# A change to a kernel

A Trainium2 kernel in raw Bass. Each change is traced through the code before it is run; then its result is given, and at the end why.

## The inputs

From the reference program:

~~~python
D_MODEL = 2048
BATCH = 1
SEQ = 128
DEPTH = 1
DEC_BATCH = 1
DEC_SEQ = 256
PAST_LEN = 128
GRID_W = 64
N_HEADS = 16
N_KV_HEADS = 4
HEAD_DIM = D_MODEL // N_HEADS
Q_WIDTH = N_HEADS * HEAD_DIM
KV_WIDTH = N_KV_HEADS * HEAD_DIM
HY_WIDTH = D_MODEL // 2
HY_SHORT_K = 3
HY_EMB_DIM = 33
HY_FILTER_HIDDEN = 64
HY_FAST_DECAY = 0.3
HY_SLOW_DECAY = 1.5
HY_DECAY_TARGET = 1e-2
N_BRANCH = 2
IN_WIDTH = Q_WIDTH + 2 * KV_WIDTH + 3 * HY_WIDTH + N_BRANCH * D_MODEL
N_EXPERTS = 16
EXPERT_FF = D_MODEL // 2
CAPACITY_FACTOR = 2
Q_BLOCK = 128
ROPE_THETA = 10000.0
NORM_EPS = 1e-6
kernel_name = 'hybrid_diffusion_attn_hyena_ec_step'
~~~

The reference program's inputs, by name, type and shape:

~~~text
x_prompt: float32 [1, 128, 2048]
x_sample: float32 [1, 256, 2048]
cache_k_ctx: float32 [1, 1, 128, 4, 128]
cache_v_ctx: float32 [1, 1, 128, 4, 128]
c: float32 [1, 2048]
c_ctx: float32 [2048]
w_ada: float32 [1, 2048, 12288]
b_ada: float32 [1, 12288]
g_pre_mix: float32 [1, 2048]
g_post_mix: float32 [1, 2048]
g_pre_ffn: float32 [1, 2048]
g_post_ffn: float32 [1, 2048]
w_in: float32 [1, 2048, 10240]
q_norm_g: float32 [1, 128]
k_norm_g: float32 [1, 128]
w_attn_o: float32 [1, 2048, 2048]
hy_conv_w: float32 [1, 3, 3072]
hy_conv_b: float32 [1, 3072]
hy_f1_w: float32 [1, 33, 64]
hy_f1_b: float32 [1, 64]
hy_sin_freq: float32 [1, 64]
hy_f2_w: float32 [1, 64, 64]
hy_f2_b: float32 [1, 64]
hy_f3_w: float32 [1, 64, 2048]
hy_skip: float32 [1, 1024]
w_hy_o: float32 [1, 1024, 2048]
w_out: float32 [1, 2048, 2048]
w_router: float32 [1, 2048, 16]
w_exp_gate: float32 [1, 16, 2048, 1024]
w_exp_up: float32 [1, 16, 2048, 1024]
w_exp_down: float32 [1, 16, 1024, 2048]
~~~

## The kernel

This version passes the check below. Parts that the changes do not touch are left out, as marked.

~~~python
from contextlib import ExitStack
import math
import numpy as np
import concourse.bass as bass
from concourse import mybir
F32 = mybir.dt.float32
ALU = mybir.AluOpType
ACT = mybir.ActivationFunctionType
AX_X = mybir.AxisListType.X
ds = bass.ds
P = 128
D = 2048
KT = D // P
NC_ = 512
HK = 8
TC, TL = 128, 256
T = TC + TL
MT = T // P
SEG = ((0, TC), (TC, T))
NH, NKV, HD = 16, 4, 128
# ... lines 21 to 25 left out
NE = 16
FF = D // 2
CAPC, CAPL = 2 * TC // NE, 2 * TL // NE
SLOTS = CAPC + CAPL
# ... lines 30 to 40 left out
PIECES, RELEASES = 24, 21
# ... lines 42 to 50 left out
def build(nc, x_prompt, x_sample, cache_k, cache_v, cols, w_ada, w_in, qk_g, w_attn_o, f1_w, f_vec, f2_w,
# ... lines 52 to 54 left out
    with ctx:
        def sb(name, n):
            return ctx.enter_context(nc.sbuf_tensor(name, [P, n], F32))
        def sem(name):
            return ctx.enter_context(nc.semaphore(name))
        def view(t, off, *dims):
            n = int(np.prod(dims))
            v = t[:, off:off + n]
            if len(dims) == 1:
                return v
            names = "abcd"[:len(dims)]
            return v.rearrange(f"p ({' '.join(names)}) -> p {' '.join(names)}",
                               **{k: d for k, d in zip(names[1:], dims[1:])})
        ring_t = sb("ring", 4 * HK * NC_)
        RA, RB, RC = sb("RA", MT * D), sb("RB", MT * D), sb("RC", MT * D)
# ... lines 70 to 79 stand in the diff
        sel16 = KC[:, N_COLS + T_SEL16:N_COLS + T_SEL16 + 16]
        slot_no = KC[:, N_COLS + T_SLOT:N_COLS + T_SLOT + 32]
        mod = view(MODS, 0, 96, 2)
        amp = view(MODS, 192, 2, KT, 2)
        gout = view(MODS, 256, 2, KT, 2)
        spec = view(RA, 0, 3, 2, HYW)
        kT = view(RA, 0, NKV, T + PAST)
        prob, probT = view(RA, 2048, 2 * 384 + TC), view(RA, 2944, 896)
# ... lines 88 to 94 stand in the diff
        dft_t = view(RC, 3072, 2560)
        fwd_l, fwd_c = view(RC, 3072, 2, 2, TL), view(RC, 4096, 2, TC)
# ... lines 97 to 103 stand in the diff
        f3 = view(RE, 9216, HYW)
        f1 = view(RE, 10240, P)
        f2 = view(RE, 10368, P)
        zf = view(RE, 11264, T)
        fv = view(RE, 11776, 3)
        hyT = view(RE, 0, 3 * HYT, T)
        first_a, first_b = view(RC, 0, 6, NC_), view(RF, 0, 2, NC_)
# ... lines 111 to 130 left out
        selL = view(RF, 2048, 2, NE, CAPL)
        x_cur = view(RF, 0, KT, SLOTS)
        s_cur = view(RF, 768, T)
# ... lines 134 to 148 left out
        selC = view(RG, 512, NE, CAPC)
        sel1L, sel1C = view(RG, 768, 2, NE1 * CAPL), view(RG, 768 + 2 * NE1 * CAPL, NE1 * CAPC)
        sel2C = view(KC, 0, NE2 * CAPC)
        wk, cum = view(RG, 1280, T), view(RG, 1664, T)
        act_s, h_s = view(RF, 1536, NC_), view(RG, 0, 2, NC_)
        ss = view(SM, 0, 12)
        neghalf = view(SM, 124, 12)
        rstd = view(SM, 24, 12)
        rstd3 = view(SM, 24, MT, 4)
        mx = view(SM, 36, 2, 3)
# ... lines 159 to 168 stand in the diff
        B_T, B_TR1 = (0, 1, 6, 7), (4, 5, 7)
        B_DOWN = ((2, 3), (0, 1), (2, 3), (0, 1))
        A0, A1 = (3, 5), (4, 0)
        def bank(b, n=512, off=0, p0=0, p1=P):
            return PS[p0:p1, b, off:off + n]
        landed = [sem(f"landed{j}") for j in range(4)]
        blocks_used = sem("blocks_used")
# ... lines 176 to 182 stand in the diff
                             "cache_in", "xres_in", "wr_in"))
        first_in, third_in, ada8_in, ada8_hi, hT_ready = (
            sem(n) for n in ("first_in", "third_in", "ada8_in", "ada8_hi", "hT_ready"))
        out_done = sem("out_done")
        cond_ready, rows_copied, cols_done = sem("cond_ready"), sem("rows_copied"), sem("cols_done")
        sumsq1, ms1, rstd1, xn1, xn1_a = (sem(n) for n in ("sumsq1", "ms1", "rstd1", "xn1", "xn1_a"))
        tr1, tr1_v, tr1_a, f_rev0 = sem("tr1"), sem("tr1_v"), sem("tr1_a"), sem("f_rev0")
        f_mm, f_arg, f_sin, f_taps, f_tapmm = (sem(n) for n in ("f_mm", "f_arg", "f_sin", "f_taps", "f_tapmm"))
        f_sumdiff, f_dft, f_spec_a, f_spec_v = (sem(n) for n in ("f_sumdiff", "f_dft", "f_spec_a", "f_spec_v"))
        mod1_read, conv_free, conv_mid = sem("mod1_read"), sem("conv_free"), sem("conv_mid")
        u_ready, u_tr, u_cp, u_dft, z_ready, z_inv, yh_done = (
            sem(n) for n in ("u_ready", "u_tr", "u_cp", "u_dft", "z_ready", "z_inv", "yh_done"))
        qkv_raw, q_ms, q_rstd, qk_done, v_done, rope_done = (
            sem(n) for n in ("qkv_raw", "q_ms", "q_rstd", "qk_done", "v_done", "rope_done"))
        at_trk, at_kT, at_trq, at_qT, at_s, at_max, at_exp, at_norm, at_trp, at_pa, at_pb, at_o, at_oc = (
            sem(n) for n in ("at_trk", "at_kT", "at_trq", "at_qT", "at_s", "at_max", "at_exp", "at_norm",
                             "at_trp", "at_pa", "at_pb", "at_o", "at_oc"))
        mod2_read, mod3_read = sem("mod2_read"), sem("mod3_read")
        one_ready, ada_used, acc_ready = sem("one_ready"), sem("ada_used"), sem("acc_ready")
        wo_mul, ms2, rstd2, diag_ready, g_bc, g_used = (
            sem(n) for n in ("wo_mul", "ms2", "rstd2", "diag_ready", "g_bc", "g_used"))
        wr_zero, wr_split, b_mm, b_copied = (sem(n) for n in ("wr_zero", "wr_split", "b_mm", "b_copied"))
        res_ready, sumsq3, sumsq_r, ms3, rstd3s, tr2, tr2_v, tr2_a = (
            sem(n) for n in ("res_ready", "sumsq3", "sumsq_r", "ms3", "rstd3s", "tr2", "tr2_v", "tr2_a"))
        lg_mm, lg_cp, lg_nat, lg_sub, lg_exp, aff_ready, aff_tr, v_ready, v_tr, sel_ready, sel2_ready = (
# ... lines 208 to 215 stand in the diff
        y_half = sem("y_half")
        sumsq4, ms4, rstd4, diag2_ready, g2_bc, g2_used, y_ready = (
            sem(n) for n in ("sumsq4", "ms4", "rstd4", "diag2_ready", "g2_bc", "g2_used", "y_ready"))
# ... lines 219 to 228 left out
        def by_pe(n):
            return sum(not from_ada(i) for i in range(n + 1))
        def by_dve(n):
            return sum(from_ada(i) for i in range(n + 1))
# ... lines 233 to 238 stand in the diff
            return w[:, c * NC_ + s * 2 * P:c * NC_ + (s + 1) * 2 * P].rearrange("(k p) n -> p k n", p=P)
        blk = ctx.enter_context(nc.Block())
        @blk.sync
        def _(sp):
            def turn(b, parts):
                for j, (w, h, c) in enumerate(parts):
                    if b is not None:
# ... lines 246 to 321 left out
            def gate_piece(w, e, i):
                return w[ds(e * D + i * 2 * P, 2 * P), :].rearrange("(p k) n -> p (k n)", k=2)
            def down_piece(e, k):
                return w_down[ds(e * FF + k * P, P), :]
# ... lines 326 to 336 stand in the diff
                    elif q < 22:
# ... lines 338 to 349 stand in the diff
                for q in range(2 * PIECES):
                    if q < 7:
                        sp.wait_ge(piece_used, base + (q - 6))
                    elif q == 7:
                        sp.wait_ge(down_done, 2 * e)
                    elif q < 22:
                        sp.wait_ge(piece_used, base + (q - q % 2 - 6))
                    elif q < 24:
                        sp.wait_ge(gu_done, 2 * e + 2)
                    elif q < 38:
                        sp.wait_ge(piece_used, base + 14 + (q - q % 2 - 22))
                    elif q < 40:
                        sp.wait_ge(gu_done, 2 * e + 4)
                    elif q % 2 == 0:
                        sp.wait_ge(piece_used, base + 28 + ((q - 40) // 2 + 1))
                    else:
                        sp.wait_ge(down_done, 2 * e + ((q - 40) // 2 + 1))
                    slot = pieces[:, q % 8, :]
                    if q < 32:
                        sp.dma_start(slot, gate_piece(w_up if q % 2 else w_gate, e + q // 16, q % 16 // 2))\
                            .then_inc(piece_in[q % 8], 16)
# ... lines 371 to 378 stand in the diff
                sp.wait_ge(y_ready, m + 1)
                dst = y_prompt if m == 0 else y_sample[(m - 1) * P:m * P, :]
# ... lines 381 to 383 left out
        def _(pe):
            mm, trp = nc.tensor.matmul, nc.tensor.transpose
# ... lines 386 to 392 left out
            def ada_cols(c, which, n):
                pe.wait_ge(rows_copied, n + 1)
                src = rowbuf if which == 0 else tmp
# ... lines 396 to 573 left out
            def keys(g, b):
                for m in range(4):
                    src = kcN[:, g * HD:(g + 1) * HD] if m == 3 else kN[:, m, g * HD:(g + 1) * HD]
# ... lines 577 to 758 left out
            for q in range(4):
                for h in range(2):
                    n = N_WO + 2 * q + h
                    block_in(n)
                    for m in range(MT):
                        if h == 0 and q >= 2:
                            pe.wait_ge(sumsq3, 3 * (q - 2) + m + 1)
                            pe.wait_ge(wo_mul, 3 * (q - 2) + m + 1)
# ... lines 767 to 779 left out
            pe.wait_ge(lg_cp, 1)
            for m in range(MT):
# ... lines 782 to 793 stand in the diff
                    pe.wait_ge(gat_lv, k - 1)
                    pe.wait_ge(gat_ca, k - 1)
                b, kk, n = 4 + k % 2, paired(k), NE1 * CAPL
                for t in range(2):
                    mm(bank(b, n), res[:, 1 + t, kk], sel1L[:, t, :], start=t == 0, stop=t == 1)
                mm(bank(2 + k % 2, NE1 * CAPC), res[:, 0, kk], sel1C, start=True, stop=True).then_inc(gat, 1)
# ... lines 800 to 808 stand in the diff
                b, kk, n = 6 + k % 2, paired(k), NE2 * CAPL
                for t in range(2):
                    mm(bank(b, n), res[:, 1 + t, kk], selL[:, t, NE1:NE, :], start=t == 0, stop=t == 1)
                mm(bank(b, NE2 * CAPC, n), res[:, 0, kk], sel2C, start=True, stop=True).then_inc(gat2, 1)
# ... lines 813 to 826 stand in the diff
                for u in range(2):
                    n = 2 * t + u
# ... lines 829 to 842 stand in the diff
                    pe.wait_ge(sc_st, pair + 1)
                if gates:
                    pe.wait_ge(e_yc, 2 * e)
                for i in range(KT // 2):
                    landing(2 * i)
                    landing(2 * i + 1)
                    for k in range(2):
                        kk = 2 * i + k
                        if first:
# ... lines 852 to 854 left out
                            pe.wait_ge(gat_ca, kk + 1)
                        for n in range(2):
# ... lines 857 to 863 stand in the diff
                    if i < KT // 2 - 1:
                        last.then_inc(piece_used, 2)
                    if i % 2 == 1:
                        beside(i // 2)
# ... lines 868 to 880 stand in the diff
                    for j in range(4):
                        o, src, i_ = bank(2 + n, SLOTS, j * SLOTS), h_s[0:SLOTS, n, j * P:(j + 1) * P], \
                            ident[0:SLOTS, 0:SLOTS]
                        last = mm(o, src, i_, start=True, stop=True) if j == 0 else trp(o, src, i_)
# ... lines 885 to 889 left out
                for k in range(HK):
                    landing(16 + k)
# ... lines 892 to 917 stand in the diff
                        q = 16 * d + 2 * i
                        landing(q)
                        landing(q + 1)
                        for k in range(2):
                            kk = 2 * i + k
                            for n in range(2):
                                for u in range(2):
                                    last = mm(bank(n, p0=64 * u, p1=64 * u + SLOTS), x_cur[:, kk, :],
                                              pieces[:, (q + u) % 8, k * FF + n * NC_:k * FF + (n + 1) * NC_],
                                              start=kk == 0, stop=kk == KT - 1)
                                if kk == KT - 1:
                                    last.then_inc(gu_done, 1)
                        if i < KT // 2 - 1:
                            last.then_inc(piece_used, 2)
                        if i % 2 == 1:
                            beside(i // 2)
                def hidden_columns(d, n, b):
                    pe.wait_ge(e_h, (e + d) * 2 + (n + 1))
                    for j in range(4):
                        o, src, i_ = bank(b + n, SLOTS, j * SLOTS), h_s[0:SLOTS, n, j * P:(j + 1) * P], \
# ... lines 938 to 940 left out
                def last_scatter(c):
# ... lines 942 to 944 left out
                    for m in range(MT):
                        n = MT * c + m
                        if n >= 4:
                            pe.wait_ge(e_acc, pair * 12 + 3 + (n - 3))
                        mm(bank(4 + n % 4), s_cur[0:64 + SLOTS, m * P:(m + 1) * P], ye[0:64 + SLOTS, c, :],
                           start=True, stop=True).then_inc(e_sc, 1)
                def down_part(c, d, r):
# ... lines 952 to 959 left out
                    if r == 1:
                        last.then_inc(down_done, 1)
                    elif c < 2:
                        last.then_inc(piece_used, 1)
                pe.wait_ge(sc_st, pair)
                gate_up(0, lambda t: scatter(pair - 1, t // MT, t % MT, t))
                scatter(pair - 1, 1, 1, 4)
# ... lines 967 to 983 stand in the diff
                            pe.wait_ge(e_yc, 2 * e + 2 * (c - 2) + (d + 1))
                        down_part(c, d, 0)
# ... lines 986 to 991 left out
        def _(act):
            A = nc.scalar.activation
            act.dma_start(col, cols).then_inc(small_in, 16)
            act.dma_start(KC[:, N_COLS:N_COLS + N_TABS], tabs).then_inc(small_in, 16)
            def squares(m):
                A(sq_scr, xn[:, m, :], ACT.Square, accum_out=ss[:, m:m + 1]).then_inc(sumsq1, 1)
# ... lines 998 to 1001 left out
            A(arg, arg, ACT.Sin).then_inc(f_sin, 1)
# ... lines 1003 to 1006 left out
            A(arg, arg, ACT.Sin).then_inc(f_sin, 1)
            act.wait_ge(rstd1, 1)
            A(xn[:, 0, :], xn[:, 0, :], ACT.Copy, scale=rstd[:, 0:1]).then_inc(xn1_a, 1)
# ... lines 1010 to 1109 left out
            def exponentials(h):
                act.wait_ge(at_max, h + 1)
                for t, (lo, hi) in enumerate(((0, 384), (384, 768), (768, 896))):
                    src = (bank(B_S[0], 384), bank(B_S[1], 384), bank(B_S[0], TC, 384))[t]
# ... lines 1114 to 1143 left out
            def row_squares(m):
                act.wait_ge(res_ready, 4 * m + 4)
                A(sq_scr, res[:, m, :], ACT.Square, accum_out=ss_r[:, m:m + 1]).then_inc(sumsq_r, 1)
                act.drain()
            def columns_copy(m, parts):
                for c in range(parts):
                    act.wait_ge(tr2, 4 * m + c + 1)
                    A(hT[:, 4 * c:4 * c + 4, m * P:(m + 1) * P], bank(B_T[c]).rearrange("p (k t) -> p k t", k=4),
                      ACT.Copy).then_inc(tr2_a, 1)
# ... lines 1153 to 1165 left out
                        columns_copy(m - 1, 4)
            columns_copy(2, 2)
            row_squares(2)
# ... lines 1169 to 1175 stand in the diff
                  bank(2 + k % 2, NE1 * CAPC).rearrange("p (e s) -> p e s", e=NE1),
                  ACT.Identity, bias=mod[:, SHIFT2 * KT + k, 0:1], scale=amp[:, 1, k, 0:1]).then_inc(gat_ca, 1)
            def gathered_rest(k):
                act.wait_ge(gat2, k + 1)
                A(xeT[:, NE1:NE, k, 0:CAPL], bank(6 + k % 2, NE2 * CAPL).rearrange("p (e s) -> p e s", e=NE2),
                  ACT.Identity, bias=mod[:, SHIFT2 * KT + k, 1:2], scale=amp[:, 1, k, 1:2])
# ... lines 1182 to 1193 stand in the diff
                for n in range(2):
                    act.wait_ge(gu_done, e * 2 + (n + 1))
# ... lines 1196 to 1204 stand in the diff
                for i in range(2):
                    act.wait_ge(down_done, e * 2 + (i + 1))
                    for u in range(2):
                        last = A(ye[64 * odd:64 * odd + SLOTS, 2 * i + u, :],
                                 bank(2 + i, p0=64 * u, p1=64 * u + SLOTS), ACT.Copy)
                    last.then_inc(e_yc, 1)
# ... lines 1211 to 1226 stand in the diff
                            act.wait_ge(e_h, 2 * (e + d) + n)
                        A(act_s[0:SLOTS, :], bank(n, p1=SLOTS), ACT.Silu).then_inc(e_silu, 1)
                def outputs(c, d):
                    act.wait_ge(down_done, 2 * e + 2 * c + (d + 1))
                    for u in range(1 if c == 3 and d == 1 else 2):
                        last = A(ye[64 * d:64 * d + SLOTS, c, u * 2 * P:(u + 1) * 2 * P],
                                 bank(B_DOWN[c][d], 2 * P, p0=64 * u, p1=64 * u + SLOTS), ACT.Copy)
                    last.then_inc(e_yc, 1)
                def squares(c):
                    for m in range(MT):
                        act.wait_ge(e_acc, 3 + 12 * (NE // 2 - 1) + MT * c + m + 1)
# ... lines 1238 to 1248 left out
        def _(pool):
            g_ = nc.gpsimd
            g_.memset(condS[:, :, :], 0.0).then_inc(cond_ready, 1)
            g_.memset(halves, 0.0)
            pool.drain()
            for c in range(2):
                g_.memset(halves[64 * c:64 * c + 64, c:c + 1], 1.0).then_inc(one_ready, 1)
# ... lines 1256 to 1263 left out
            g_.memset(arg[HF:P, 0:2 * TC:TC], 0.0).then_inc(f_rev0, 1)
            pool.drain()
            inv_root(ms1, 1, MT, rstd1)
            with pool.Fori(0, 5) as i:
                pool.wait_ge(q_ms, i + 1)
                g_.tensor_tensor(rstd, ss, neghalf, ALU.pow).then_inc(q_rstd, 1)
            pool.wait_ge(mod3_read, 1)
            g_.memset(wr[:, :, :], 0.0)
            g_.memset(ones, 1.0).then_inc(wr_zero, 1)
# ... lines 1273 to 1275 left out
                               w_router.rearrange("(c p j) e -> p c j e", p=P, j=2)[:, :, j, :]).then_inc(wr_in, 16)
            for m in range(MT):
                pool.wait_ge(ms2, m + 1)
# ... lines 1279 to 1316 stand in the diff
                                 ALU.pow).then_inc(rstd4, 1)
        @blk.vector
        def _(dve):
            V = nc.vector
            ts_, tt, stt = V.tensor_scalar, V.tensor_tensor, V.scalar_tensor_tensor
            def mean_square(sem_in, n_in, cols_, width, done):
                dve.wait_ge(sem_in, n_in)
                ts_(ss[:, 0:cols_], ss[:, 0:cols_], 1.0 / width, EPS, ALU.mult, ALU.add).then_inc(done, 1)
            def sine_argument(src_bank, bias, n):
# ... lines 1326 to 1336 left out
                ts_(a, a, PI_IN, -PI_IN, ALU.min, ALU.max).then_inc(f_arg, 1)
# ... lines 1338 to 1342 left out
            for m in range(1, MT):
                ts_(xn[:, m, :], xn[:, m, :], rstd[:, m:m + 1], None, ALU.mult).then_inc(xn1, 1)
# ... lines 1345 to 1365 left out
            def modulate_a(i):
                dve.wait_ge(cols_done, 2 * i + 2)
                for part in (SHIFT1, SCALE1):
                    lo = part * KT + 4 * i
# ... lines 1370 to 1506 left out
            def qk_rotate(i, m):
# ... lines 1508 to 1516 left out
                other = rot[:, m - 1, 1, :].unsqueeze(1).to_broadcast([P, 4, HD])
# ... lines 1518 to 1650 left out
            for c in range(2):
                V.tensor_reduce(wr_sum[:, c * NE:(c + 1) * NE], wr_shift[:, c, :, :].rearrange("p k e -> p e k"),
                                AX_X, ALU.add).then_inc(wr_split, 1)
            def residual(m):
                V.tensor_reduce(smx[:, m:m + 1], ss[:, 4 * m:4 * m + 4], AX_X, ALU.add)
                dve.drain()
                ts_(smx[:, m:m + 1], smx[:, m:m + 1], 0.25 / D, EPS, ALU.mult, ALU.add).then_inc(ms2, 1)
                dve.wait_ge(rstd2, m + 1)
                for c in range(4):
                    cs = slice(c * NC_, (c + 1) * NC_)
                    stt(out=res[:, m, cs], in0=mix[:, m, cs], scalar=rstd[:, m:m + 1], in1=res[:, m, cs],
                        op0=ALU.mult, op1=ALU.add).then_inc(res_ready, 1)
            dve.wait_ge(b_mm, 1)
            V.tensor_copy(b_row[:, :, :], bank(6, 2 * NE).rearrange("p (c e) -> p c e", c=2)).then_inc(b_copied, 1)
# ... lines 1665 to 1670 left out
            for c in range(2, 4):
                dve.wait_ge(tr2, 8 + c + 1)
                V.tensor_copy(hT[:, 4 * c:4 * c + 4, 2 * P:3 * P], bank(B_T[c]).rearrange("p (k t) -> p k t", k=4))\
# ... lines 1674 to 1721 stand in the diff
                ts_(to_c, selC[:, e0:e1, :].rearrange("p e s -> p (e s)"), rstd_r[:, 0:1], None, ALU.mult).then_inc(ready, 1)
                for t in range(2):
                    ts_(to_l(t), selL[:, t, e0:e1, :].rearrange("p e s -> p (e s)"), rstd_r[:, 1 + t:2 + t], None,
                        ALU.mult).then_inc(ready, 1)
            selection(0, NE1)
            normalised(0, NE1, sel1C, lambda t: sel1L[:, t, :], sel_ready)
            def gated(m):
# ... lines 1729 to 1735 stand in the diff
                ts_(xeT[:, 0:NE1, k, 0:CAPL], bank(4 + k % 2, NE1 * CAPL).rearrange("p (e s) -> p e s", e=NE1),
                    amp[:, 1, k, 1:2], mod[:, SHIFT2 * KT + k, 1:2], ALU.mult, ALU.add).then_inc(gat_lv, 1)
                if k == 1:
                    selection(NE1, NE)
                    dve.wait_ge(selg_zero, 1)
# ... lines 1741 to 1744 left out
            def accumulate(pair, i, m, t):
                for u in range(2):
                    n = 2 * t + u
                    q = slice((2 * i + u) * NC_, (2 * i + u + 1) * NC_)
                    dve.wait_ge(e_sc, pair * 12 + (n + 1))
                    tt(facc[:, m, q], facc[:, m, q], bank(4 + n % 3), ALU.add).then_inc(e_acc, 1)
            def products(e, n):
                dve.wait_ge(e_silu, e * 2 + (n + 1))
                tt(h_s[0:SLOTS, n, :], act_s[0:SLOTS, :], bank(n, p0=64, p1=64 + SLOTS), ALU.mult).then_inc(e_h, 1)
# ... lines 1754 to 1757 left out
            def gates(n):
                gate_rows(1, g2_rows, 2, diag2_ready, g2_bc, g2_used, n, n + 2)
            def expert(e, pair=None, with_gates=False):
                for t in range(4):
                    if pair is not None:
                        accumulate(pair, t // MT, t % MT, t)
                    if with_gates:
                        if t == 0:
                            dve.wait_ge(wr_zero, 2)
                        gates(2 * t)
                products(e, 0)
                products(e, 1)
                products_to_columns(e, 0)
                products_to_columns(e, 1)
# ... lines 1772 to 1781 stand in the diff
            with dve.Fori(2, NE // 2 - 2) as p:
                expert(p * 2, pair=p - 1)
                expert(p * 2 + 1)
            expert(NE - 4, pair=NE // 2 - 3)
            expert(NE - 3, with_gates=True)
            expert(NE - 2, pair=NE // 2 - 2)
# ... lines 1788 to 1793 left out
            def last_sum(c, m):
                n, cs = MT * c + m, slice(c * NC_, (c + 1) * NC_)
                dve.wait_ge(e_sc, 12 * (NE // 2 - 1) + n + 1)
                tt(facc[:, m, cs], facc[:, m, cs], bank(4 + n % 4), ALU.add).then_inc(e_acc, 1)
                dve.drain()
                tt(f_g[:, m, cs], facc[:, m, cs], g2_rows[:, min(m, 1), cs], ALU.mult)
            def mean_root(m):
# ... lines 1801 to 1803 left out
                ts_(smx[:, m:m + 1], smx[:, m:m + 1], 1.0 / D, EPS, ALU.mult, ALU.add).then_inc(ms4, 1)
            def finish(m):
                dve.wait_ge(rstd4, m + 1)
                stt(out=res[:, m, :], in0=f_g[:, m, :], scalar=rstd[:, m:m + 1], in1=res[:, m, :],
                    op0=ALU.mult, op1=ALU.add).then_inc(y_ready, 1)
# ... lines 1809 to 1823 left out
def tables():
# ... lines 1825 to 1842 left out
    def positions(L):
# ... lines 1844 to 1849 left out
        lo, hi = math.log(1e-2) / 1.5, math.log(1e-2) / 0.3
# ... lines 1851 to 1906 left out
~~~

## The check

Each version is built for the chip and then run in the instruction-level simulator with its race detector on. The run must end, and the outputs must be finite and agree with the reference within bounds. A version can fail by a data race, a semaphore race, a deadlock, NaN or inf, wrong values, a read of memory that it has not written, or a refusal by the build. The simulator fills memory that was never written with NaN and refuses most reads of bytes that still belong to an earlier tile.

## Change 1, to the kernel above

~~~diff
--- before.py
+++ after.py
@@ -70,10 +70,12 @@
         RE, RF, RG = sb("RE", 2 * MT * D), sb("RF", 3072), sb("RG", 2048)
         KC = sb("KC", N_COLS + N_TABS)
         MODS = sb("MODS", 192 + 64 + 64)
-        SM = sb("SM", 136)
+        SM = sb("SM", 184)
         ring = view(ring_t, 0, 4, HK, NC_)
         wide = view(ring_t, 0, 4, KT, 2 * P)
         pieces = view(ring_t, 0, 8, 2 * FF)
+        homes = [pieces[:, j, :] for j in range(8)] + [view(RC, j * 2 * FF, 2 * FF) for j in range(3)] + \
+            [view(RE, j, 2 * FF) for j in (8192, 10240, 6144)]
         col = KC[:, 0:N_COLS]
         ident = KC[:, N_COLS + T_ID:N_COLS + T_ID + P]
         sel2 = KC[:, N_COLS + T_SEL2:N_COLS + T_SEL2 + 2]
@@ -88,7 +90,7 @@
         qT = view(RA, 3840, T)
         res = view(RA, 0, MT, D)
         hT = view(RB, 0, KT, T)
-        scat = view(RB, 0, NE // 2, T)
+        selG = view(RB, 0, MT, NE // 2, P)
         ye = view(RB, 3072, 4, NC_)
         xn = view(RC, 0, MT, D)
         Z = view(RC, 0, 3, 2, NC_)
@@ -97,7 +99,6 @@
         inv_l, inv_c = view(RC, 4352, 2, 2, TL), view(RC, 5376, 2, TC)
         rope_t = view(RC, 5632, 2, 2, HD)
         mixT = view(RC, 0, KT, T)
-        selG = view(RC, 0, MT, NE // 2, P)
         facc = view(RC, 0, MT, D)
         hN = view(RE, 0, MT, D)
         dec = view(RE, 6144, MT, HYW)
@@ -159,10 +160,10 @@
         nb = view(SM, 42, 2, 3)
         rs = view(SM, 48, 2, 3)
         ri = view(SM, 54, 2, 3)
-        aff = view(SM, 60, MT, NE)
-        vsel = view(SM, 0, MT, NE)
-        smx = view(SM, 108, MT)
-        m8 = view(SM, 112, 8)
+        AT = (1, 0, 2)
+        aff, vsel = view(SM, 56, 4, NE), view(SM, 136, MT, NE)
+        smx = view(SM, 20, MT)
+        m8 = view(SM, 12, 8)
         rstd_r, ss_r = view(SM, 48, MT), view(SM, 51, MT)
         PS = ctx.enter_context(nc.psum_tensor("PS", [P, 8, 512], F32))
         F0, F1, B_Q, B_S, B_P, B_O = 3, 4, 5, (0, 1), (2, 7), 6
@@ -176,7 +177,7 @@
         hy_tile, qkv_tile, gate_tile, proj_tile, wo_tile = (
             sem(n) for n in ("hy_tile", "qkv_tile", "gate_tile", "proj_tile", "wo_tile"))
         gate_read, mixed = sem("gate_read"), sem("mixed")
-        piece_in = [sem(f"piece_in{j}") for j in range(8)]
+        piece_in = [sem(f"piece_in{j}") for j in range(11)]
         piece_used, gu_done, down_done = sem("piece_used"), sem("gu_done"), sem("down_done")
         small_in, x_in, xs_in, filt_in, f3_in, dec_in, dft_in, inv_in, qk_in, cache_in, xres_in, wr_in = (
             sem(n) for n in ("small_in", "x_in", "xs_in", "filt_in", "f3_in", "dec_in", "dft_in", "inv_in", "qk_in",
@@ -208,8 +209,7 @@
             sem(n) for n in ("lg_mm", "lg_cp", "lg_nat", "lg_sub", "lg_exp", "aff_ready", "aff_tr",
                              "v_ready", "v_tr", "sel_ready", "sel2_ready"))
         gat, gat_lv, gat_ca, gat2, gat2_a = (sem(n) for n in ("gat", "gat_lv", "gat_ca", "gat2", "gat2_a"))
-        selg_zero, ye_zero, sg_ready, sg_tr, sg_cp = (
-            sem(n) for n in ("selg_zero", "ye_zero", "sg_ready", "sg_tr", "sg_cp"))
+        selg_zero, ye_zero, sg_ready, sg_tr = (sem(n) for n in ("selg_zero", "ye_zero", "sg_ready", "sg_tr"))
         facc_zero, xe_st, sc_st, e_silu, e_h, e_htr, e_hT, e_yc, e_sc, e_acc = (
             sem(n) for n in ("facc_zero", "xe_st", "sc_st", "e_silu", "e_h", "e_htr", "e_hT", "e_yc", "e_sc",
                              "e_acc"))
@@ -233,6 +233,25 @@
         def qkv_at(i):
             return N_QKV + 2 * i + 2 * max(0, i - 4)
         QKV_ORDER = (4, 5, 0, 1, 2, 3)
+        SHRUNK = (6, 7, 11, 12, 13, 0, 1, 2, 3, 4, 5)
+        def home_of(e, q):
+            if e < 2:
+                return (e * PIECES + q) % 14
+            return SHRUNK[q % 11] if e == 2 else q % 8
+        def sem_of(home):
+            return home if home < 8 else 8 + (home - 8) // 2
+        def loads_of(e, q):
+            mine = [g for g in range(3 * PIECES) if sem_of(home_of(*divmod(g, PIECES))) == sem_of(home_of(e, q))]
+            if e >= 3:
+                return len(mine) + q // 8 + 1
+            g = e * PIECES + q
+            other = [h for h in mine if home_of(*divmod(h, PIECES)) != home_of(e, q) and g < h < g + 3]
+            return sum(h <= max([g] + other) for h in mine)
+        def behind(e, q):
+            g = e * PIECES + q
+            for d in range(g - 1, -1, -1):
+                if home_of(*divmod(d, PIECES)) == home_of(e, q):
+                    return divmod(d, PIECES)
         def block(w, h, c):
             return w[h * HK * P:(h + 1) * HK * P, ds(c * NC_, NC_)].rearrange("(k p) n -> p k n", p=P)
         def columns_of(w, c, s):
@@ -326,11 +345,38 @@
             def down_quarter(e, c, r):
                 rows = e * FF + r * NC_
                 return w_down[rows:rows + NC_, c * NC_:(c + 1) * NC_].rearrange("(k p) n -> p k n", p=P)
-            def expert(e, first=False):
+            def piece_free(e, q):
+                if q < 14:
+                    sp.wait_ge(piece_used, e * RELEASES + 2 * (q // 2 + 1))
+                elif q < 16:
+                    sp.wait_ge(gu_done, 2 * e + 2)
+                elif q < 23:
+                    sp.wait_ge(piece_used, e * RELEASES + 14 + (q - 15))
+                else:
+                    sp.wait_ge(down_done, 2 * e + 2)
+            def load_piece(e, q, home):
+                if q < 16:
+                    sp.dma_start(homes[home], gate_piece(w_up if q % 2 else w_gate, e, q // 2)).then_inc(piece_in[sem_of(home)], 16)
+                else:
+                    sp.dma_start(homes[home], down_piece(e, q - 16)).then_inc(piece_in[sem_of(home)], 16)
+            def first_expert():
                 for q in range(PIECES):
-                    if first and q < 8:
+                    if q < 8:
                         sp.wait_ge(blocks_used, by_pe(N_EX - 4 + q // 2))
-                    elif q < 7:
+                    elif q == 11:
+                        sp.wait_ge(wo_mul, 4 * MT)
+                    elif q == 13:
+                        sp.wait_ge(lg_sub, 1)
+                    elif q >= 14:
+                        piece_free(*behind(0, q))
+                    load_piece(0, q, home_of(0, q))
+            def early_expert(e):
+                for q in range(PIECES):
+                    piece_free(*behind(e, q))
+                    load_piece(e, q, home_of(e, q))
+            def expert(e):
+                for q in range(PIECES):
+                    if q < 7:
                         sp.wait_ge(piece_used, e * RELEASES + (q - 6))
                     elif q == 7:
                         sp.wait_ge(down_done, e * 2)
@@ -338,12 +384,7 @@
                         sp.wait_ge(piece_used, e * RELEASES + (q - q % 2 - 6))
                     else:
                         sp.wait_ge(gu_done, e * 2 + 2)
-                    slot = pieces[:, q % 8, :]
-                    if q < 16:
-                        sp.dma_start(slot, gate_piece(w_up if q % 2 else w_gate, e, q // 2))\
-                            .then_inc(piece_in[q % 8], 16)
-                    else:
-                        sp.dma_start(slot, down_piece(e, q - 16)).then_inc(piece_in[q % 8], 16)
+                    load_piece(e, q, q % 8)
             def last_two():
                 e = NE - 2
                 base = e * RELEASES
@@ -371,8 +412,10 @@
                     else:
                         sp.dma_start(slot.rearrange("p (k n) -> p k n", k=4),
                                      down_quarter(e + q % 4 // 2, (q - 32) // 4, q % 2)).then_inc(piece_in[q % 8], 16)
-            expert(0, first=True)
-            with sp.Fori(1, NE - 2) as e:
+            first_expert()
+            early_expert(1)
+            early_expert(2)
+            with sp.Fori(3, NE - 2) as e:
                 expert(e)
             last_two()
             for m in range(MT):
@@ -782,12 +825,12 @@
                 last = mm(bank(3, NE, m * NE), lgr[:, m * P:(m + 1) * P], sel16, start=True, stop=True)
             last.then_inc(lg_nat, 1)
             pe.wait_ge(aff_ready, 1)
-            for m in range(MT):
-                last = trp(bank(4, P, m * P, p1=NE), aff[:, m, :], ident)
+            for t in range(2):
+                last = trp(bank(4, P, t * P, p1=2 * NE), aff[:, 2 * t:2 * t + 2, :].rearrange("p a e -> p (a e)"), ident)
             last.then_inc(aff_tr, 1)
             pe.wait_ge(v_ready, 1)
-            for m in range(MT):
-                last = trp(bank(5, NE, m * NE), cum[0:NE, m * P:(m + 1) * P], ident[0:NE, 0:NE])
+            for t in range(2):
+                last = trp(bank(5, 2 * NE, t * 2 * NE), cum[0:2 * NE, t * P:(t + 1) * P], ident[0:2 * NE, 0:2 * NE])
             last.then_inc(v_tr, 1)
             def gather(k):
                 if k >= 2:
@@ -800,9 +843,9 @@
             def gather_rest(k):
                 if k == 0:
                     pe.wait_ge(sel2_ready, 3)
-                    pe.wait_ge(sg_cp, 2 * MT)
+                    pe.wait_ge(e_acc, 3 + 12)
                 elif k == 8:
-                    pe.wait_ge(e_acc, 3 + 12)
+                    pe.wait_ge(e_acc, 3 + 24)
                     pe.wait_ge(gat2_a, k - 1)
                 elif k > 1:
                     pe.wait_ge(gat2_a, k - 1)
@@ -813,14 +856,11 @@
             pe.wait_ge(sel_ready, 3)
             gather(0)
             gather(1)
-            def scatter_matrices(t):
-                for n in (2 * t, 2 * t + 1):
-                    pe.wait_ge(sg_ready, t + 1)
-                    if n >= 4:
-                        pe.wait_ge(sg_cp, n - 3)
-                    for j in range(4):
-                        last = trp(bank(4 + n % 4, P, j * P), selG[:, t, n % 2 * 4 + j, :], ident)
-                    last.then_inc(sg_tr, 1)
+            def scatter_matrix(p):
+                pe.wait_ge(e_acc, p * 12 + 3)
+                for m in range(MT):
+                    last = trp(bank(4, P, m * P), selG[:, m, ds(p, 1), :].rearrange("x o s -> x (o s)"), ident)
+                last.then_inc(sg_tr, 1)
             def scatter(pair, i, m, t):
                 if m == 0:
                     pe.wait_ge(e_yc, pair * 4 + (i + 3))
@@ -829,14 +869,15 @@
                     pe.wait_ge(e_acc, pair * 12 + (n + 1))
                     mm(bank(4 + n % 3), s_cur[0:64 + SLOTS, m * P:(m + 1) * P],
                        ye[0:64 + SLOTS, 2 * i + u, :], start=True, stop=True).then_inc(e_sc, 1)
-            def expert(e, pair=None, first=False, rest=None, gates=False):
+            def expert(e, pair=None, turn=None, at=3, rest=None, gates=False):
+                first = at == 0
                 def beside(t):
                     if pair is not None:
                         scatter(pair, t // MT, t % MT, t)
                     if gates and t < 4:
                         broadcast_gates(2 * t, 2, ones2, diag2_ready, g2_bc, g2_used)
                 def landing(q):
-                    pe.wait_ge(piece_in[q % 8], e * 48 + 16 * (q // 8 + 1))
+                    pe.wait_ge(piece_in[sem_of(home_of(at, q))], (e - at) * 48 + 16 * loads_of(at, q))
                 if not first:
                     pe.wait_ge(xe_st, e)
                 if pair is not None:
@@ -857,7 +898,7 @@
                             for u in range(2):
                                 last = mm(bank(n, p0=64 * u, p1=64 * u + SLOTS),
                                           xeT[:, 0, kk, :] if first else x_cur[:, kk, :],
-                                          pieces[:, (2 * i + u) % 8, k * FF + n * NC_:k * FF + (n + 1) * NC_],
+                                          homes[home_of(at, 2 * i + u)][:, k * FF + n * NC_:k * FF + (n + 1) * NC_],
                                           start=kk == 0, stop=kk == KT - 1)
                             if kk == KT - 1:
                                 last.then_inc(gu_done, 1)
@@ -868,13 +909,13 @@
                     if rest is not None and i < 5:
                         gather_rest(rest + i)
                 def between(j):
-                    if first:
-                        scatter_matrices(j)
                     if rest is not None:
                         gather_rest(rest + 5 + j)
                 if gates:
                     pe.wait_ge(g2_used, 8)
                 beside(4)
+                if turn is not None:
+                    scatter_matrix(turn)
                 between(0)
                 for n in range(2):
                     pe.wait_ge(e_h, e * 2 + (n + 1))
@@ -892,26 +933,29 @@
                     for i in range(2):
                         for u in range(2):
                             last = mm(bank(2 + i, p0=64 * u, p1=64 * u + SLOTS), hTe[:, k, :],
-                                      pieces[:, k, (2 * i + u) * NC_:(2 * i + u + 1) * NC_],
+                                      homes[home_of(at, 16 + k)][:, (2 * i + u) * NC_:(2 * i + u + 1) * NC_],
                                       start=k == 0, stop=k == HK - 1)
                         if k == HK - 1:
                             last.then_inc(down_done, 1)
                     if k < HK - 1:
                         last.then_inc(piece_used, 1)
-            expert(0, first=True)
-            expert(1, rest=0)
-            expert(2, pair=0)
-            expert(3, rest=8)
+            expert(0, at=0)
+            pe.wait_ge(sg_ready, MT)
+            expert(1, at=1, turn=0)
+            expert(2, at=2, pair=0)
+            expert(3, turn=1, rest=0)
+            expert(4, pair=1)
+            expert(5, turn=2, rest=8)
             pe.wait_ge(gat2_a, KT)
-            with pe.Fori(2, NE // 2 - 2) as p:
+            with pe.Fori(3, NE // 2 - 2) as p:
                 expert(p * 2, pair=p - 1)
-                expert(p * 2 + 1)
+                expert(p * 2 + 1, turn=p)
             expert(NE - 4, pair=NE // 2 - 3)
-            expert(NE - 3, gates=True)
+            expert(NE - 3, turn=NE // 2 - 2, gates=True)
             def last_two():
                 e, pair = NE - 2, NE // 2 - 1
                 def landing(q):
-                    pe.wait_ge(piece_in[q % 8], e * 48 + 16 * (q // 8 + 1))
+                    pe.wait_ge(piece_in[q % 8], (e - 3) * 48 + 16 * (loads_of(3, 0) + q // 8))
                 def gate_up(d, beside):
                     pe.wait_ge(xe_st, e + d)
                     for i in range(KT // 2):
@@ -967,17 +1011,16 @@
                 hidden_columns(0, 0, 2)
                 hidden_columns(0, 1, 2)
                 scatter(pair - 1, 1, 2, 5)
-                gate_up(1, lambda t: None)
+                gate_up(1, lambda t: scatter_matrix(pair) if t == 1 else None)
                 pe.wait_ge(e_hT, 2 * e + 2)
                 down_part(0, 0, 0)
                 down_part(0, 0, 1)
-                pe.wait_ge(e_acc, pair * 12 + 3)
+                pe.wait_ge(sc_st, pair + 1)
                 hidden_columns(1, 0, 4)
                 hidden_columns(1, 1, 4)
                 pe.wait_ge(e_hT, 2 * e + 4)
                 down_part(0, 1, 0)
                 down_part(0, 1, 1)
-                pe.wait_ge(sc_st, pair + 1)
                 for c in range(1, 4):
                     for d in range(2):
                         if c > 1:
@@ -1169,7 +1212,7 @@
             act.wait_ge(lg_mm, MT)
             A(lgr, bank(2, T), ACT.Copy).then_inc(lg_cp, 1)
             act.wait_ge(lg_sub, 1)
-            A(aff[:, :, :], aff[:, :, :], ACT.Exp).then_inc(lg_exp, 1)
+            A(aff[:, 0:MT, :], aff[:, 0:MT, :], ACT.Exp).then_inc(lg_exp, 1)
             def gathered(k):
                 act.wait_ge(gat, k + 1)
                 A(xeT[:, 0:NE1, k, CAPL:SLOTS],
@@ -1182,12 +1225,10 @@
                 A(xeT[:, NE1:NE, k, CAPL:SLOTS],
                   bank(6 + k % 2, NE2 * CAPC, NE2 * CAPL).rearrange("p (e s) -> p e s", e=NE2),
                   ACT.Identity, bias=mod[:, SHIFT2 * KT + k, 0:1], scale=amp[:, 1, k, 0:1]).then_inc(gat2_a, 1)
-            def scatter_matrices(t):
-                for n in (2 * t, 2 * t + 1):
-                    act.wait_ge(sg_tr, n + 1)
-                    A(scat[:, n % 2 * 4:n % 2 * 4 + 4, t * P:(t + 1) * P],
-                      bank(4 + n % 4).rearrange("p (j t) -> p j t", j=4), ACT.Copy).then_inc(sg_cp, 1)
-            def expert(e, odd, first=False, rest=None):
+            def scatter_matrix(p):
+                act.wait_ge(sg_tr, p + 1)
+                A(s_cur, bank(4, T), ACT.Copy).then_inc(sc_st, 1)
+            def expert(e, odd, turn=None, rest=None):
                 if rest is not None:
                     for i in range(5):
                         gathered_rest(rest + i)
@@ -1196,9 +1237,8 @@
                     if n:
                         act.wait_ge(e_h, e * 2 + 1)
                     A(act_s[0:SLOTS, :], bank(n, p1=SLOTS), ACT.Silu).then_inc(e_silu, 1)
-                if first:
-                    for t in range(MT):
-                        scatter_matrices(t)
+                if turn is not None:
+                    scatter_matrix(turn)
                 if rest is not None:
                     for i in range(5, 8):
                         gathered_rest(rest + i)
@@ -1211,16 +1251,20 @@
             for k in range(KT):
                 gathered(k)
             act.wait_ge(ye_zero, 1)
-            expert(0, 0, first=True)
-            expert(1, 1, rest=0)
+            expert(0, 0)
+            expert(1, 1, turn=0)
             expert(2, 0)
-            expert(3, 1, rest=8)
-            with act.Fori(2, NE // 2 - 1) as p:
+            expert(3, 1, turn=1, rest=0)
+            expert(4, 0)
+            expert(5, 1, turn=2, rest=8)
+            with act.Fori(3, NE // 2 - 1) as p:
                 expert(p * 2, 0)
-                expert(p * 2 + 1, 1)
+                expert(p * 2 + 1, 1, turn=p)
             def last_two():
                 e = NE - 2
                 for d in range(2):
+                    if d:
+                        scatter_matrix(NE // 2 - 1)
                     for n in range(2):
                         act.wait_ge(gu_done, 2 * (e + d) + (n + 1))
                         if d or n:
@@ -1279,38 +1323,30 @@
                 g_.tensor_tensor(rstd[:, m:m + 1], smx[:, m:m + 1], neghalf[:, m:m + 1], ALU.pow).then_inc(rstd2, 1)
             pool.wait_ge(ms3, 1)
             g_.tensor_tensor(rstd_r, ss_r, neghalf[:, 0:MT], ALU.pow).then_inc(rstd3s, 1)
+            pool.wait_ge(lg_mm, MT)
             g_.memset(selG[:, :, :, :], 0.0).then_inc(selg_zero, 1)
-            pool.wait_ge(lg_mm, MT)
             g_.memset(ye[:, :, :], 0.0).then_inc(ye_zero, 1)
             pool.wait_ge(gat_lv, KT)
             pool.wait_ge(gat_ca, KT)
-            def scatter_matrix(p):
-                pool.wait_ge(e_sc, p * 12)
-                g_.tensor_copy(s_cur, scat[:, ds(p, 1), :].rearrange("p o t -> p (o t)")).then_inc(sc_st, 1)
             def next_inputs(e):
                 pool.wait_ge(gu_done, e * 2 + 2)
                 g_.tensor_copy(x_cur[:, :, :], xeT[:, ds(e + 1, 1), :, :].rearrange("p o k s -> p (o k) s"))\
                     .then_inc(xe_st, 1)
             next_inputs(0)
             next_inputs(1)
-            pool.wait_ge(sg_cp, 2 * MT)
-            g_.tensor_copy(s_cur, scat[:, 0, :]).then_inc(sc_st, 1)
             g_.memset(facc[:, :, :], 0.0).then_inc(facc_zero, 1)
-            next_inputs(2)
-            scatter_matrix(1)
-            next_inputs(3)
+            for e in range(2, 5):
+                next_inputs(e)
             pool.wait_ge(gat2_a, KT)
-            with pool.Fori(2, NE // 2 - 2) as p:
+            next_inputs(5)
+            with pool.Fori(3, NE // 2 - 2) as p:
                 next_inputs(p * 2)
-                scatter_matrix(p)
                 next_inputs(p * 2 + 1)
             pool.drain()
             g_.memset(ones2, 1.0).then_inc(wr_zero, 1)
             next_inputs(NE - 4)
-            scatter_matrix(NE // 2 - 2)
             next_inputs(NE - 3)
             next_inputs(NE - 2)
-            scatter_matrix(NE // 2 - 1)
             for m in range(MT):
                 pool.wait_ge(ms4, m + 1)
                 g_.tensor_tensor(rstd[:, m:m + 1], smx[:, m:m + 1], neghalf[:, m:m + 1],
@@ -1674,48 +1710,49 @@
                     .then_inc(tr2_v, 1)
             dve.wait_ge(sumsq_r, MT)
             ts_(ss_r, ss_r, 1.0 / D, EPS, ALU.mult, ALU.add).then_inc(ms3, 1)
+            V.memset(aff[:, MT, :], -1.0)
             dve.wait_ge(rstd3s, 1)
             dve.wait_ge(lg_nat, 1)
             for m in range(MT):
-                stt(out=aff[:, m, :], in0=PS[:, 3, m * NE:(m + 1) * NE], scalar=rstd_r[:, m:m + 1],
+                stt(out=aff[:, AT[m], :], in0=PS[:, 3, m * NE:(m + 1) * NE], scalar=rstd_r[:, m:m + 1],
                     in1=b_row[:, min(m, 1), :], op0=ALU.mult, op1=ALU.add)
             dve.drain()
+            real = aff[:, 0:MT, :]
             def over_experts(v):
                 return v.unsqueeze(2).to_broadcast([P, MT, NE])
-            V.tensor_reduce(smx, aff[:, :, :], AX_X, ALU.max)
+            V.tensor_reduce(smx, real, AX_X, ALU.max)
             dve.drain()
-            tt(aff[:, :, :], aff[:, :, :], over_experts(smx), ALU.subtract).then_inc(lg_sub, 1)
+            tt(real, real, over_experts(smx), ALU.subtract).then_inc(lg_sub, 1)
             dve.wait_ge(lg_exp, 1)
             dve.drain()
-            V.tensor_reduce(smx, aff[:, :, :], AX_X, ALU.add)
+            V.tensor_reduce(smx, real, AX_X, ALU.add)
             dve.drain()
             V.reciprocal(smx, smx)
             dve.drain()
-            tt(aff[:, :, :], aff[:, :, :], over_experts(smx), ALU.mult).then_inc(aff_ready, 1)
+            tt(real, real, over_experts(smx), ALU.mult).then_inc(aff_ready, 1)
             dve.wait_ge(aff_tr, 1)
-            V.tensor_copy(wk[0:NE, :], bank(4, T, p1=NE))
-            for (lo, hi), cap in zip(SEG, (CAPC, CAPL)):
-                for _ in range(cap // 8):
-                    dve.drain()
-                    V.max(m8[0:NE, :], wk[0:NE, lo:hi])
-                    dve.drain()
-                    V.match_replace(wk[0:NE, lo:hi], m8[0:NE, :], wk[0:NE, lo:hi], -1.0)
+            for r in range(CAPL // 8):
+                n = 2 * NE if r < CAPC // 8 else NE
+                src = bank(4, TL, p1=n) if r == 0 else wk[0:n, 0:TL]
+                V.max(m8[0:n, :], src)
+                dve.drain()
+                V.match_replace(wk[0:n, 0:TL], m8[0:n, :], src, -1.0)
+                dve.drain()
+            w2, c2 = wk[0:2 * NE, 0:TL], cum[0:2 * NE, 0:TL]
+            ts_(w2, w2, 0.0, None, ALU.is_lt)
             dve.drain()
-            ts_(wk[0:NE, :], wk[0:NE, :], 0.0, None, ALU.is_lt)
+            V.tensor_tensor_scan(c2, w2, w2, 0.0, ALU.add, ALU.max)
             dve.drain()
-            for lo, hi in SEG:
-                V.tensor_tensor_scan(cum[0:NE, lo:hi], wk[0:NE, lo:hi], wk[0:NE, lo:hi], 0.0, ALU.add, ALU.max)
-            dve.drain()
-            tt(cum[0:NE, :], cum[0:NE, :], wk[0:NE, :], ALU.mult).then_inc(v_ready, 1)
+            tt(c2, c2, w2, ALU.mult).then_inc(v_ready, 1)
             dve.wait_ge(v_tr, 1)
             V.tensor_copy(vsel[:, :, :], PS[:, 5, 0:MT * NE].rearrange("p (m e) -> p m e", e=NE))
             dve.drain()
             def selection(e0, e1):
                 n = e1 - e0
-                tt(selC[:, e0:e1, :], vsel[:, 0, e0:e1].unsqueeze(2).to_broadcast([P, n, CAPC]),
+                tt(selC[:, e0:e1, :], vsel[:, AT[0], e0:e1].unsqueeze(2).to_broadcast([P, n, CAPC]),
                    slot_no[:, 0:CAPC].unsqueeze(1).to_broadcast([P, n, CAPC]), ALU.is_equal)
                 for t in range(2):
-                    tt(selL[:, t, e0:e1, :], vsel[:, 1 + t, e0:e1].unsqueeze(2).to_broadcast([P, n, CAPL]),
+                    tt(selL[:, t, e0:e1, :], vsel[:, AT[1 + t], e0:e1].unsqueeze(2).to_broadcast([P, n, CAPL]),
                        slot_no.unsqueeze(1).to_broadcast([P, n, CAPL]), ALU.is_equal)
                 dve.drain()
             def normalised(e0, e1, to_c, to_l, ready):
@@ -1729,7 +1766,7 @@
                 s, o, n = (selC[:, :, :], CAPL, CAPC) if m == 0 else (selL[:, m - 1, :, :], 0, CAPL)
                 for u in range(2):
                     last = tt(selG[:, m, :, 64 * u + o:64 * u + o + n], s[:, u:NE:2, :],
-                              aff[:, m, u:NE:2].unsqueeze(2).to_broadcast([P, NE // 2, n]), ALU.mult)
+                              aff[:, AT[m], u:NE:2].unsqueeze(2).to_broadcast([P, NE // 2, n]), ALU.mult)
                 last.then_inc(sg_ready, 1)
             for k in range(KT):
                 dve.wait_ge(gat, k + 1)
@@ -1772,10 +1809,10 @@
                 if pair is not None:
                     accumulate(pair, 1, 1, 4)
                     accumulate(pair, 1, 2, 5)
+            dve.wait_ge(gat_ca, KT)
+            V.memset(SM[:, 121:122], 0.0).then_inc(e_acc, 3)
             expert(0)
             expert(1)
-            dve.wait_ge(sg_cp, 2 * MT)
-            V.memset(SM[:, 121:122], 0.0).then_inc(e_acc, 3)
             dve.wait_ge(facc_zero, 1)
             expert(2, pair=0)
             expert(3)
~~~

### Trace

1. Hunks in order.
- SM grows from 136 to 184 columns. `homes` lists 14 weight slots: 8 in the ring, 3 in RC, and 3 in RE at 8192, 10240 and 6144.
- `scat` goes. `selG` moves from RC to RB 0..3072.
- `aff` becomes 4 groups at SM 56; `vsel` 136, `smx` 20, `m8` 12; `AT = (1, 0, 2)`.
- `piece_in` has 11 semaphores; `sg_cp` goes.
- `home_of`, `sem_of`, `loads_of`, `behind` appear. SP loads experts 0 to 2 over the homes.
- PE: two wide transposes each for aff and cum; `scatter_matrix(p)` per pair in bank 4; `gather_rest` in experts 3 and 5; new landing counts; `last_two` reordered.
- ACT writes `s_cur` from bank 4. Pool drops its scatter copies and clears facc after `next_inputs(1)`.
- DVE: joint top-k over 32 rows; the `e_acc` base of 3 comes before `expert(0)`.

2. SM layout. ss 0..12, m8 12..20, smx 20..23, rstd 24..36, rstd_r 48..51, ss_r 51..54, aff 56..120, the dummy at 121, neghalf 124..136, vsel 136..184. aff overlaps `ri` (54..60), which the printed softmax names put in attention, well before. No live overlap is printed. Growth is 192 bytes.

3. Routing layout. Tile 0 (prompt) goes to group 1, tile 1 to 0, tile 2 to 2, and group 3 is memset to -1. The first transpose gives rows 0..15 = sample tokens 0..127 and rows 16..31 = prompt. The second gives rows 0..15 = sample tokens 128..255 and rows 16..31 = -1. So bank 4 holds [32, 256], all written before `aff_tr`.

4. Top-k. `CAPL // 8` is 4 rounds; `n` is 32 for r=0,1 and 16 for r=2,3. That is 16 prompt and 32 sample picks, matching the capacities. Round 0 reads PSUM and writes all of wk[0:32, 0:256], so no later read is of unwritten bytes. The Trainium skill's PSUM page lets VectorE read PSUM at any dtype and exempts the match-replace pair's inputs from the one-PSUM-input limit. Drains separate each dependent pair.
Do the -1 pads count as chosen? `is_lt` 0.0 marks them 1, but they sit in columns 128..255, after the prompt in the scan, and land in columns 48..63 of bank 5. `PS[:, 5, 0:MT * NE]` copies 0..47. They drop out.

5. `vsel[:, AT[0]]` and `vsel[:, AT[1 + t]]` pick groups 1, 0, 2; `gated` uses `aff[:, AT[m]]`. rstd_r keeps tile order, and the stt writes `AT[m]` with `rstd_r[:, m]`. Consistent.

6. Homes by expert. e=0: q0..13 to homes 0..13, q14..23 to 0..9. e=1 starts at g=24: q0..3 to 10..13, q4..17 to 0..13, q18..23 to 0..5. e=2: q0,1 to 6,7; q2..4 to 11..13; q5..10 to 0..5; q11,12 to 6,7; q13..15 to 11..13; q16..23 to 0..7. Expert 3 then finds its `q % 8` predecessor in the same place as before: q=0 waits 63-6=57 = 42+14+1, and q=7 waits `down_done` 6.

7. Releases. `piece_free` for gate pieces gives 2*(q//2+1), matching `then_inc(piece_used, 2)`; q14,15 use gu_done; q16..22 use 14+(q-15), one per k; q23 uses down_done. Each wait names an older piece whose release needs only loads already issued (g=28 waits for q14, hence q0..15). No cycle.

8. Shared semaphores: homes 8/9, 10/11, 12/13. The Trainium skill's DMA page warns that two DMAs in flight on one semaphore can fill each other's count. g=8,9, 22,23 and 36,37 are neighbours; `other` makes the first wait cover both. Likewise 10,11, 24,25, 38,39 and 12,13, 26,27, 40,41. In e=2, q3 and q4 (g=51,52) lie in different matmul pairs, but landing(3) includes 52. Home 11 alone follows at g=50 and 61. The next load on any shared semaphore is issued only after PE saw the full count, for instance 51 after q16 of expert 1, whose landing also covered 41. Closed.

9. Steady counts. Homes 0..5 get 4 loads in experts 0,1 and 2 in expert 2; homes 6,7 get 3 and 3. All are 6. So `loads_of(3, 0) + q // 8` in `last_two` is right for every `q % 8`, with (14-3)*48 for experts 3..13.

10. RC. q8..10 of expert 0 follow q6,7's wait on the block at N_EX-1, which fits the last wo matmuls reading `mixT`; that wo block numbering is partly left out. RC homes are last used by expert 1 at q12,13,14, all gate/up. Pool clears facc after `gu_done` 4, so after those reads. DVE waits facc_zero before pair 0.

11. RE. The xeT view is left out; 16*16*48 = 12288 is RE's size. NE1 and NE2 are left out too; the sizes fit 6 and 10, which would put the first gather in 0..4608, below the homes at 6144, and the rest over them. `gather_rest` starts in expert 3, after expert 2's last home-13 read in PE order, and ACT writes after `gat2`. Experts 0..5 come from the first gather; `next_inputs(5)` follows `gat2_a` 16. The waits `wo_mul` 12 and `lg_sub` 1 guard earlier RE tenants whose views are not printed; no conflict shows.

12. selG in RB 0..3072 replaces hT; Pool now waits `lg_mm` before the memset, and DVE waits `selg_zero`. PE waits `sg_ready` MT before expert 1. ye is at 3072, disjoint.

13. Bank 4. `scatter_matrix(0)` waits e_acc 3, issued by DVE after its own gat_lv reads and `gat_ca` KT. p=1 waits 15, so all 12 sums of pair 0 have been read out. Scatter of pair p waits `sc_st` p+1, after ACT's read of bank 4. The s_cur overwrite follows the transposes, which follow the older scatters on PE, whose matmuls the skill says complete in program order. No collision.

14. Banks 6, 7. gather_rest(0) waits 15, gather_rest(8) waits 27 (pair 1 done in expert 4). Scatter of pair 1 waits e_yc 7, which ACT gives after gathered_rest(7), so bank 6 is free.

15. Turns: 0..2 in experts 1, 3, 5; p=3..5 in the loop; 6 in expert 13; 7 in `last_two`. ACT runs the same sequence. In expert 13 PE passes `g2_used` 8 first.

16. `last_two`: scatter(6) ends before `gate_up(1)`; at t=1 PE waits e_acc 87. DVE reaches that from hidden columns issued earlier. ACT's `scatter_matrix(7)` precedes its d=1 Silu and needs only that transpose. `sc_st` 8 then guards banks 4,5 before `hidden_columns(1, 0, 4)`. No cycle.

17. New operand: a PE transpose reading `selG[:, m, ds(p, 1), :]` with a loop register. Its partition dim is whole and the inner run is 128 contiguous fp32. The Trainium skill does not say such an offset is barred on TensorE.

18. Forecast. No fault follows. The riskiest access is RC reuse by pieces ahead of facc, closed by `pool.wait_ge(gu_done, e * 2 + 2)` at e=1. The residual risk lies in unprinted RE tenants and the register-offset transpose. A pass is expected.

Verdict before the run: it passes the check (chance of passing: 77 in 100).

### Result

The version was refused by the build.

~~~text
AssertionError: a register-held lhsT / LDWEIGHTS address is not supported with float32 operands
  line 426, in build: @blk.tensor
  line 952, in _: expert(p * 2 + 1, turn=p)
  line 918, in expert: scatter_matrix(turn)
  line 862, in scatter_matrix: last = trp(bank(4, P, m * P), selG[:, m, ds(p, 1), :].rearrange("x o s -> x (o s)"), ident)
~~~

## Trying a fix

The build refuses a float32 lhsT whose address is held in a register. The innermost line is `last = trp(bank(4, P, m * P), selG[:, m, ds(p, 1), :]...)`, called at `expert(p * 2 + 1, turn=p)`. A transpose takes its data as the stationary operand, and `pe.Fori(3, NE // 2 - 2)` makes `p` a register. Turns 0 to 2 pass Python integers, so they were built. The change set this off by moving the choice of pair from Pool's `tensor_copy` to PE. Step 17 looked at this operand but let it pass. A repair has to give each transpose a constant address. The loop covers only `p` = 3, 4, 5, so a Python `range` supplies it with every count unchanged. A staging copy would need 384 free columns and another handshake. Turns 6 and 7 are already constants; ACT uses `p` only in waits.

~~~diff
--- before.py
+++ after.py
@@ -948,5 +948,5 @@
             expert(5, turn=2, rest=8)
             pe.wait_ge(gat2_a, KT)
-            with pe.Fori(3, NE // 2 - 2) as p:
+            for p in range(3, NE // 2 - 2):
                 expert(p * 2, pair=p - 1)
                 expert(p * 2 + 1, turn=p)
~~~

With `p` an integer, every `selG` slice read by PE has a fixed start, and PE issues experts 6 to 11 with the same order and wait values as the loop. The other engines may keep their loops, since semaphores alone join them. The PE program grows by two more copies of the body. The larger risk is a fault that the refusal hid: the ACT, Pool and DVE blocks come later, and the early weight homes rest on RE tenants not printed. Chance of passing: 83 in 100.

The patched version passed the check.

The pass confirms that constant addresses for turns 3 to 5 satisfy the build, and that the later ACT, Pool and DVE blocks and the early weight homes hide no fault that the check finds; the patched version was not run on a chip. The patch cures the fault and adds no wait. It gives up the rolled loop: PE's program now holds the loop body three times. No other printed place needs mending.

## Why change 1 failed

The rule is the build's own: it takes no register-held address for a float32 stationary operand. The Trainium skill's TensorE page gives a transpose as in.T @ identity, and `sb` makes `RB`, where `selG` lies, `F32`. Before the change, Pool copied `scat[:, ds(p, 1), :]` into `s_cur`, so PE's stationary operand had a fixed address. The build refuses this version, so no program exists and nothing reaches a chip.

The trace in hindsight. Step 17 reached the right operand and closed it wrongly. It named the loop register and the fp32 run and checked the partition dim, but it did not work out that the input is the stationary operand, so it never asked whether a float32 stationary operand may take a register-held address. Finding no bar was taken as permission. Step 15 had already listed p=3..5 as the loop's turns.

The printed code gave the warning. In both printed cases, register-selected data went through Pool before PE used it as lhsT: `g_.tensor_copy(x_cur[:, :, :], xeT[:, ds(e + 1, 1), :, :]...)` feeds the matmuls' fixed `x_cur[:, kk, :]`, and the removed Pool `scatter_matrix(p)` filled `s_cur` likewise. The change deleted the second staging and put the index into a PE stationary operand. The patched version makes the index a constant by unrolling PE's loop instead.

Step 18 named the transpose only as a residual risk and ranked RC reuse above it, so its "No fault follows" and its forecast of a pass were wrong. The recounted piece loads, semaphore totals and SM columns hold.

To carry over. When a change moves a loop-indexed slice onto TensorE, check whether the index is a Fori register and whether the slice is the float32 stationary operand of a matmul or transpose. If it is, this build refuses it: either copy the slice first to a fixed address, or unroll TensorE's loop so that the index is a constant.
